# A change to a kernel

A Trainium2 kernel in Tile. Each change is traced through the code before it is run; then its result is given, and at the end why.

## The inputs

From the reference program:

~~~python
D_MODEL = 1024
BATCH = 1
SEQ = 512
DEPTH = 2
GRID_W = 64
CTX_LEN = 256
N_MIXERS = 2
N_HEADS = 8
KV_HEADS = 2
GROUP = N_HEADS // KV_HEADS
HEAD_DIM = D_MODEL // N_HEADS
Q_DIM = N_HEADS * HEAD_DIM
KV_DIM = KV_HEADS * HEAD_DIM
AXIS_DIM = HEAD_DIM // 2
AXIS_PAIRS = AXIS_DIM // 2
ROPE_THETA = 10000.0
Q_BLOCK = 128
ATTN_SCALE = 1.0 / math.sqrt(HEAD_DIM)
POOL_WINDOWS = (2, 4, 8, 16)
POOL_GROUPS = len(POOL_WINDOWS)
POOL_CH = D_MODEL // POOL_GROUPS
D_FF = 2816
CONV_W = 3
N_MOD = 6
EPS = 1e-6
kernel_name = "hybrid_attn_pool_convffn_diffusion_trunk"
_drawn_inputs = setup_inputs
def setup_inputs(seed: int = 0) -> dict:
    key = jax.random.key(seed)
    ks = jax.random.split(key, 32)
    f32 = jnp.float32
    n_attn = (DEPTH + N_MIXERS - 1) // N_MIXERS
    n_pool = DEPTH // N_MIXERS
    nrm = lambda k, shape, s: jax.random.normal(k, shape, f32) * s
    gain = lambda k, shape: 1.0 + 0.05 * jax.random.normal(k, shape, f32)
    return {
        "x": nrm(ks[0], (BATCH, SEQ, D_MODEL), 1.0),
        "c": nrm(ks[1], (BATCH, D_MODEL), 1.0),
        "ctx": nrm(ks[2], (BATCH, CTX_LEN, D_MODEL), 1.0),
        "c_ctx": nrm(ks[3], (D_MODEL,), 1.0),
        "w_mod": nrm(ks[4], (DEPTH, D_MODEL, N_MOD * D_MODEL), 0.5 * D_MODEL ** -0.5),
        "b_mod": nrm(ks[5], (DEPTH, N_MOD * D_MODEL), 0.02),
        "g_pre_mix": gain(ks[6], (DEPTH, D_MODEL)),
        "g_post_mix": gain(ks[7], (DEPTH, D_MODEL)),
        "g_pre_ffn": gain(ks[8], (DEPTH, D_MODEL)),
        "g_post_ffn": gain(ks[9], (DEPTH, D_MODEL)),
        "w_qkv": nrm(ks[10], (n_attn, D_MODEL, Q_DIM + 2 * KV_DIM), D_MODEL ** -0.5),
        "g_q": gain(ks[11], (n_attn, HEAD_DIM)),
        "g_k": gain(ks[12], (n_attn, HEAD_DIM)),
        "w_o": nrm(ks[13], (n_attn, Q_DIM, D_MODEL), Q_DIM ** -0.5),
        "w_pool": nrm(ks[14], (n_pool, POOL_GROUPS, POOL_CH, POOL_CH), POOL_CH ** -0.5),
        "b_pool": nrm(ks[15], (n_pool, POOL_GROUPS, POOL_CH), 0.02),
        "pool_scale": gain(ks[16], (n_pool, D_MODEL)),
        "w_up": nrm(ks[17], (DEPTH, D_MODEL, 2 * D_FF), D_MODEL ** -0.5),
        "conv_w": nrm(ks[18], (DEPTH, CONV_W, D_FF), CONV_W ** -0.5),
        "conv_b": nrm(ks[19], (DEPTH, D_FF), 0.02),
        "w_down": nrm(ks[20], (DEPTH, D_FF, D_MODEL), D_FF ** -0.5),
    }
def setup_inputs(seed=0):
    import zlib
    import numpy as np
    out = dict(_drawn_inputs(seed))
    spreads = {}
    factors = {'g_pre_mix': 3.556,
     'g_post_mix': 2.795,
     'g_post_ffn': 2.804,
     'g_q': 8.0,
     'g_k': 8.0,
     'b_pool': 8.0,
     'pool_scale': 4.211,
     'conv_b': 8.0}
    for name, (base, spread) in spreads.items():
        noise = np.random.default_rng([zlib.crc32(name.encode()), seed]).standard_normal(out[name].shape)
        drawn = base * np.exp(spread * noise) if base else spread * noise
        out[name] = __import__('jax').numpy.asarray(drawn.astype(out[name].dtype))
    for name, factor in factors.items():
        out[name] = (out[name] * factor).astype(out[name].dtype)
    return out
~~~

## The kernel

This version passes the check below.

~~~python
import math
from contextlib import ExitStack
import numpy as np
import concourse.bass as bass
import concourse.tile as tile
from concourse import mybir
from concourse._compat import with_exitstack
from concourse.masks import make_identity
F32 = mybir.dt.float32
F32R = mybir.dt.float32r
AF = mybir.ActivationFunctionType
ALU = mybir.AluOpType
AX = mybir.AxisListType
P = 128
D = 1024
SEQ = 512
CTX = 256
KT = D // P
TT = SEQ // P
CT = CTX // P
H = 8
KV = 2
GRP = H // KV
HD = 128
NK = SEQ + CTX
NKT = NK // P
DFF = 2816
FT = DFF // P
GRID_W = 64
THETA = 10000.0
EPS = 1e-6
SCALE = 1.0 / math.sqrt(HD)
WINDOWS = (2, 4, 8, 16)
HALO = 8
BI, BE = P + 2 * HALO, P + HALO
BW = BI + 2 * BE
NSLOT = 64
PE_TILE = 5
@with_exitstack
def trunk(ctx: ExitStack, tc: tile.TileContext, a, out: bass.AP):
    nc = tc.nc
    V, S, G, T = nc.vector, nc.scalar, nc.gpsimd, nc.tensor
    big = ctx.enter_context(tc.tile_pool(name="big", bufs=1))
    wp = ctx.enter_context(tc.tile_pool(name="wp", bufs=5))
    work = ctx.enter_context(tc.tile_pool(name="work", bufs=4))
    const = ctx.enter_context(tc.tile_pool(name="const", bufs=1))
    small = ctx.enter_context(tc.tile_pool(name="small", bufs=4))
    dram = ctx.enter_context(tc.tile_pool(name="dram", bufs=2, space=bass.MemoryType.DRAM))
    def psum_pool(name, side="left"):
        return tc.tile_pool(name=name, bufs=1, space=bass.MemoryType.PSUM, reuse_waits="tile", side=side)
    banks = ExitStack()
    psum = banks.enter_context(psum_pool("psum0"))
    bank_ = [psum.tile([P, 512], F32, name=f"b{i}") for i in range(8)]
    def bank(i):
        return bank_[i]
    start = nc.bump_sbuf(0)[0]
    nc.bump_sbuf(-start % 2048)
    base = nc.bump_sbuf(NSLOT * 2048)[0]
    assert base % 2048 == 0
    def place(name, i, shape, dt=F32R):
        return nc.alloc_sbuf_tensor_at(name, [P, *shape], dt, offset=base + int(i * 2048)).ap()
    def slots(name, i, n, dt=F32R):
        return place(name, i, (n, 512), dt)
    def flat(z):
        return z.rearrange("p a b -> p (a b)")
    def rows(name, i, n=2, dt=F32):
        return flat(slots(name, i, n, dt))
    def F(z):
        return z.bitcast(F32)
    ident = const.tile([P, P], F32, name="ident")
    make_identity(nc, ident)
    mhalf = const.tile([P, 8], F32, name="mhalf")
    G.memset(mhalf, -0.5)
    ones = const.tile([P, P], F32R, name="ones")
    one32 = slots("one32", 16, 1, F32)[:, 0, :P]
    V.memset(one32, 0.0)
    V.memset(one32[0:1, :], 1.0)
    V.memset(one32[32:33, :], 1.0)
    V.tensor_copy(ones, one32)
    gcols = const.tile([P, 4, 2, KT], F32, name="gcols")
    bmod = const.tile([P, 2, 6, KT], F32, name="bmod")
    convc = const.tile([P, 2, FT, 4], F32, name="convc")
    mods = const.tile([P, 2, 6, KT], F32, name="mods")
    cmods = const.tile([P, 2, KT], F32, name="cmods")
    Acol = const.tile([P, 2, 2, KT], F32, name="Acol")
    Acx = const.tile([P, KT], F32, name="Acx")
    Gcol = const.tile([P, 2, 2, KT], F32, name="Gcol")
    scrow = rows("scrow", 60)
    Grow = big.tile([P, D], F32, name="Grow")
    cvt = slots("cvt", 62, 2, F32)
    h32 = big.tile([P, KT, P], F32, name="h32")
    x = [big.tile([P, D], F32, name=f"x{t}") for t in range(TT)]
    def mm3(ps, lhs, rhs, first, last):
        (lh, ll), (rh, rl) = lhs, rhs
        T.matmul(ps, lh, rh, start=first, stop=False)
        T.matmul(ps, lh, rl, start=False, stop=False)
        T.matmul(ps, ll, rh, start=False, stop=last)
    def split(hi, lo, src):
        S.copy(hi, src)
        V.tensor_sub(lo, src, F(hi))
    def load_raw(src):
        raw = wp.tile([P, 1024], F32, tag="raw", name="raw", bufs=2)
        nc.sync.dma_start(out=raw, in_=src)
        return raw
    def load_w(src, n, dst=None):
        raw = load_raw(src)
        if dst is None:
            hi = wp.tile([P, 1024], F32R, tag="whi", name="whi")
            lo = wp.tile([P, 1024], F32R, tag="wlo", name="wlo")
        else:
            hi, lo = dst
        split(hi, lo, raw)
        return tuple(z.rearrange("p (a b) -> p a b", a=n) for z in (hi, lo))
    def row_tile(name):
        return work.tile([P, D], F32, tag="row", name=name)
    def power(v, n):
        r = small.tile([P, 4], F32, tag="rr", name="rr")
        G.tensor_tensor(r[:, :n], v, mhalf[:, :n], op=ALU.pow)
        return r[:, :n]
    def rstd(ss, n, dim):
        v = small.tile([P, 4], F32, tag="rv", name="rv")
        V.tensor_scalar(v[:, :n], ss, 1.0 / dim, EPS, op0=ALU.mult, op1=ALU.add)
        return power(v[:, :n], n)
    HALVES = (slice(0, 512), slice(512, D))
    def rstd_halves(halves, junk):
        ss = small.tile([P, 2], F32, tag="ss2", name="ss2")
        v = small.tile([P, 2], F32, tag="rv2", name="rv2")
        for c in range(2):
            S.activation(junk[:, HALVES[c]], halves[c], AF.Square, accum_out=ss[:, c:c + 1])
        V.tensor_scalar(v[:, 0:1], ss[:, 0:1], 1.0 / D, EPS, op0=ALU.mult, op1=ALU.add)
        V.tensor_scalar(v[:, 1:2], ss[:, 1:2], 1.0 / D, v[:, 0:1], op0=ALU.mult, op1=ALU.add)
        return power(v[:, 1:2], 1)
    def rstd_row(src, junk):
        ss = small.tile([P, 1], F32, tag="ss", name="ss")
        S.activation(junk, src, AF.Square, accum_out=ss)
        return rstd(ss, 1, D)
    mjunk = rows("mjunk", 50)
    mraw = [lambda: row_tile("mraw")]
    def mod_chunk(i, v, j):
        raw = mraw[0]()
        nc.sync.dma_start(out=raw, in_=a["w_mod"][i, v, j])
        bias = bmod[:, i, v, j:j + 1]
        V.tensor_tensor_reduce(raw, raw, scrow, 1.0, bias, ALU.mult, ALU.add, mods[:, i, v, j:j + 1])
    def mod_vector(i, v, then=None):
        def last():
            mod_chunk(i, v, KT - 1)
            if then is not None:
                then()
        return [lambda j=j: mod_chunk(i, v, j) for j in range(KT - 1)] + [last]
    def gain_col(i, n):
        V.scalar_tensor_tensor(Acol[:, i, n, :], mods[:, i, 3 * n + 1, :], 1.0, gcols[:, n, i, :],
                               op0=ALU.add, op1=ALU.mult)
    def gate_col(i, n):
        V.tensor_mul(Gcol[:, i, n, :], mods[:, i, 3 * n + 2, :], gcols[:, 2 + n, i, :])
    def to_row(dst, col):
        d = dram.tile([KT, P], F32, tag="bounce", name="bounce")
        nc.sync.dma_start(out=d.rearrange("j p -> p j"), in_=col)
        nc.sync.dma_start(out=dst, in_=d.rearrange("j p -> (j p)").unsqueeze(0).broadcast_to([P, D]))
    bg = []
    def background(n):
        for _ in range(min(n, len(bg))):
            bg.pop(0)()
    hT = slots("hT", 0, 2 * KT)
    def h_ops(sl):
        return [(hT[:, k, sl], hT[:, KT + k, sl]) for k in range(KT)]
    def halves(z):
        return [z[:, c] for c in HALVES]
    def pre_norm(t, pair, xn, A, Bc, E=V):
        r = rstd_halves(halves(x[t]), xn)
        ps = [z.rearrange("p (j s) -> p j s", s=P) for z in pair]
        sl = slice(t * P, (t + 1) * P)
        for c in range(2):
            E.tensor_scalar(xn[:, HALVES[c]], x[t][:, HALVES[c]], r, None, op0=ALU.mult)
            for j in range(4):
                f = 4 * c + j
                T.transpose(ps[c][:, j, :], xn[:, f * P:(f + 1) * P], ident)
        for c in range(2):
            for j in range(4):
                f = 4 * c + j
                if c == 0:
                    V.tensor_scalar(h32[:, f, :], ps[c][:, j, :], A[:, f:f + 1], Bc[:, f:f + 1],
                                    op0=ALU.mult, op1=ALU.add)
                else:
                    S.activation(h32[:, f, :], ps[c][:, j, :], AF.Identity, bias=Bc[:, f:f + 1], scale=A[:, f:f + 1])
        for c in range(2):
            k = slice(4 * c, 4 * c + 4)
            split(hT[:, k, sl], hT[:, KT + 4 * c:KT + 4 * c + 4, sl], h32[:, k, :])
    def post_norm(y, row, Gt, t, dst=None):
        r = rstd_halves(y, row)
        for c in range(2):
            V.tensor_mul(row[:, HALVES[c]], y[c], Gt[:, HALVES[c]])
        for c in range(2):
            xc = x[t][:, HALVES[c]]
            V.scalar_tensor_tensor(xc, row[:, HALVES[c]], r, xc, op0=ALU.mult, op1=ALU.add)
            if dst is not None:
                nc.sync.dma_start(out=dst[:, HALVES[c]], in_=xc)
    def out_proj(tiles, order, lhs, src, nk, done, each, last=4, dst=()):
        nb = nk // 2
        def block(t, c, kk, w):
            for k2 in range(2):
                k = 2 * kk + k2
                mm3(B2[t][c], lhs(k, t), (w[0][:, k2, :], w[1][:, k2, :]), k == 0, k == nk - 1)
        tail = []
        for c in range(2):
            for kk in range(nb):
                n = kk - (nb - last) if c else -1
                w = load_w(src(c, kk), 2, dst[n] if 0 <= n < len(dst) else None)
                if n >= 0:
                    tail.append((kk, w))
                else:
                    for t in (order if c == 0 and kk == 0 else tiles):
                        block(t, c, kk, w)
                each(c, kk)
        for t in tiles:
            for kk, w in tail:
                block(t, 1, kk, w)
            done(t)
    crow = row_tile("crow")
    nc.sync.dma_start(out=crow, in_=a["c"][0].broadcast_to([P, D]))
    S.activation(scrow, crow, AF.Silu)
    nc.sync.dma_start(out=bmod, in_=a["b_mod"])
    nc.sync.dma_start(out=gcols, in_=a["gcols"])
    cscrow = rows("cscrow", 48)
    mraws = [rows(f"mraw{n}", i) for n, i in enumerate((54, 56, 58, 62))]
    first = [(v, j) for j in range(KT) for v in range(2)]
    pe_raw = []
    cols = small.tile([P, KT, 2], F32, name="cols", bufs=1)
    nc.sync.dma_start(out=cols, in_=a["ccols"])
    S.activation(cols, cols, AF.Silu)
    modrow = small.tile([2, 256], F32, name="modrow", bufs=1)
    def first_load():
        raw = mraws[-len(first) % 4]
        v, j = first.pop(0)
        if j == PE_TILE:
            nc.sync.dma_start(out=raw, in_=a["w_mod0"][v])
            pe_raw.append(raw.rearrange("p (k f) -> p k f", k=4))
            if v == 1:
                m = bank(7)[0:2, 256:512]
                for k in range(KT):
                    T.matmul(m, cols[:, k, :], pe_raw[k // 4][:, k % 4, :], start=k == 0, stop=k == KT - 1)
                S.copy(modrow, m)
                mc = bank(7)[:, 256:260]
                for w in range(2):
                    T.transpose(mc[:, 2 * w:2 * w + 2], modrow[:, w * P:(w + 1) * P], ident[0:2, 0:2])
                V.tensor_add(mods[:, 0, 0:2, j], mc[:, 0:4:2], bmod[:, 0, 0:2, j])
                V.tensor_add(cmods[:, :, j], mc[:, 1:4:2], bmod[:, 0, 0:2, j])
            return
        nc.sync.dma_start(out=raw, in_=a["w_mod"][0, v, j])
        bias = bmod[:, 0, v, j:j + 1]
        V.tensor_tensor_reduce(mjunk, raw, cscrow, 1.0, bias, ALU.mult, ALU.add, cmods[:, v, j:j + 1])
        V.tensor_tensor_reduce(raw, raw, scrow, 1.0, bias, ALU.mult, ALU.add, mods[:, 0, v, j:j + 1])
    ccrow = row_tile("ccrow")
    nc.sync.dma_start(out=ccrow, in_=a["c"][1].broadcast_to([P, D]))
    S.activation(cscrow, ccrow, AF.Silu)
    first_load()
    xnT = []
    for n in range(CT + TT):
        xn = rows(f"xn{n}", 16 + 2 * n)
        if n < CT:
            src = row_tile("cx")
            nc.sync.dma_start(out=src, in_=a["ctx"][n * P:(n + 1) * P, :])
        else:
            src = x[n - CT]
            nc.sync.dma_start(out=src, in_=a["x"][(n - CT) * P:(n - CT + 1) * P, :])
        r = rstd_row(src, xn)
        S.activation(xn, src, AF.Copy, scale=r)
        xnT.append(xn)
        if n % 2 == 1:
            first_load()
    cTs = [(slots(f"cT{n}", 44 + 2 * n, 2), slots(f"c32{n}", 52 + n, 1, F32)[:, 0, :CTX]) for n in range(2)]
    hh32 = h32.rearrange("p (n a) b -> p n (a b)", n=2)
    wkv = []
    for j in range(KT):
        while first and first[0][1] <= j + 1:
            first_load()
        js = slice(j, j + 1)
        V.scalar_tensor_tensor(Acol[:, 0, 0, js], mods[:, 0, 1, js], 1.0, gcols[:, 0, 0, js], op0=ALU.add, op1=ALU.mult)
        V.scalar_tensor_tensor(Acx[:, js], cmods[:, 1, js], 1.0, gcols[:, 0, 0, js], op0=ALU.add, op1=ALU.mult)
        if j % 2 == 0:
            i = 28 + 2 * j
            wkv.append(load_w(a["w_qkv"][2, j // 2], 2, (rows(f"wkvh{j}", i, dt=F32R), rows(f"wkvl{j}", i + 2, dt=F32R))))
        f = slice(j * P, (j + 1) * P)
        for n in range(CT + TT):
            tp = bank(7)[:, n * P:(n + 1) * P] if n < CT else bank(6)[:, (n - CT) * P:(n - CT + 1) * P]
            T.transpose(tp, xnT[n][:, f], ident)
        cT, c32 = cTs[j % 2]
        h1 = hh32[:, j % 2, :]
        S.activation(h1, bank(6), AF.Identity, bias=mods[:, 0, 0, js], scale=Acol[:, 0, 0, js])
        S.activation(c32, bank(7)[:, :CTX], AF.Identity, bias=cmods[:, 0, js], scale=Acx[:, js])
        split(hT[:, j, :], hT[:, KT + j, :], h1)
        split(cT[:, 0, :CTX], cT[:, 1, :CTX], c32)
        w = (wkv[j // 2][0][:, j % 2, :], wkv[j // 2][1][:, j % 2, :])
        for n in range(CT + TT):
            if n < CT:
                lhs = [cT[:, z, n * P:(n + 1) * P] for z in range(2)]
            else:
                lhs = h_ops(slice((n - CT) * P, (n - CT + 1) * P))[j]
            mm3(bank(n), lhs, w, j == 0, j == KT - 1)
    rope = slots("rope", 44, 2, F32).rearrange("p c (t d) -> p c t d", d=HD)
    gqk = row_tile("gqk")
    ropeg = [slots(f"ropeg{n}", 56 + 2 * n, 2, F32).rearrange("p c (t d) -> p c t d", d=HD) for n in range(2)]
    def fold_rope():
        nc.sync.dma_start(out=rope, in_=a["rope"])
        nc.sync.dma_start(out=gqk[:, :HD], in_=a["g_q"].broadcast_to([P, HD]))
        nc.sync.dma_start(out=gqk[:, HD:2 * HD], in_=a["g_k"].broadcast_to([P, HD]))
        nc.sync.dma_start(out=convc, in_=a["conv"])
        V.tensor_scalar(gqk[:, :HD], gqk[:, :HD], SCALE, None, op0=ALU.mult)
        for n in (1, 0):
            gv = gqk[:, n * HD:(n + 1) * HD]
            V.tensor_mul(ropeg[n][:, 0], rope[:, 0], gv.unsqueeze(1).broadcast_to([P, TT, HD]))
            for ax in range(2):
                for hf in range(2):
                    d0, d1 = ax * 64 + hf * 32, ax * 64 + (1 - hf) * 32
                    V.tensor_mul(ropeg[n][:, 1, :, d0:d0 + 32], rope[:, 1, :, d0:d0 + 32],
                                 gv[:, d1:d1 + 32].unsqueeze(1).broadcast_to([P, TT, 32]))
    def rotate(src, n, t, nh, t1, t2):
        cos, sin = ropeg[n][:, 0, t], ropeg[n][:, 1, t]
        V.tensor_mul(t1.rearrange("p (h d) -> p h d", d=HD), src.rearrange("p (h d) -> p h d", d=HD),
                     cos.unsqueeze(1).broadcast_to([P, nh, HD]))
        s4 = src.rearrange("p (y f d) -> p y f d", f=2, d=32)
        o4 = t2.rearrange("p (y f d) -> p y f d", f=2, d=32)
        r4 = sin.rearrange("p (x f d) -> p x f d", f=2, d=32)
        for hf in range(2):
            V.tensor_mul(o4[:, :, hf, :].rearrange("p (h x) d -> p h x d", x=2),
                         s4[:, :, 1 - hf, :].rearrange("p (h x) d -> p h x d", x=2),
                         r4[:, :, hf, :].unsqueeze(1).broadcast_to([P, nh, 2, 32]))
        V.tensor_add(t1, t1, t2)
    kvg = [place(f"kv{g}", 16 + 6 * g, (4, NK)) for g in range(KV)]
    kT = [[kvg[g][:, z, :] for z in range(2)] for g in range(KV)]
    vT = [[kvg[g][:, 2 + z, :].rearrange("p (n d) -> p n d", d=HD) for z in range(2)] for g in range(KV)]
    def do_kv(n):
        ps = bank(n)
        k = ps[:, :KV * HD]
        ssk = small.tile([P, 4], F32, tag="ssk", name="ssk")
        row = row_tile("kn")
        t1, t2, kn = (row[:, i * 256:(i + 1) * 256] for i in range(3))
        for h in range(KV):
            S.activation(kn[:, h * HD:(h + 1) * HD], k[:, h * HD:(h + 1) * HD], AF.Square, accum_out=ssk[:, h:h + 1])
        r = rstd(ssk[:, :KV], KV, HD)
        vi = TT + n if n < CT else n - CT
        for g in range(KV):
            split(vT[g][0][:, vi, :], vT[g][1][:, vi, :], ps[:, (KV + g) * HD:(KV + g + 1) * HD])
        if n < CT:
            for h in range(KV):
                V.scalar_tensor_tensor(kn[:, h * HD:(h + 1) * HD], k[:, h * HD:(h + 1) * HD], r[:, h:h + 1],
                                       gqk[:, HD:2 * HD], op0=ALU.mult, op1=ALU.mult)
        else:
            rotate(k, 1, n - CT, KV, t1, t2)
            for h in range(KV):
                S.activation(kn[:, h * HD:(h + 1) * HD], t1[:, h * HD:(h + 1) * HD], AF.Copy, scale=r[:, h:h + 1])
        for g in range(KV):
            T.transpose(ps[:, g * P:(g + 1) * P], kn[:, g * HD:(g + 1) * HD], ident)
        for g in range(KV):
            split(kT[g][0][:, vi * P:(vi + 1) * P], kT[g][1][:, vi * P:(vi + 1) * P], ps[:, g * P:(g + 1) * P])
    qT = [[slots(f"qT{c}{z}", 28 + 8 * c + 4 * z, 4) for z in range(2)] for c in range(KV)]
    pT = [[place(f"pT{n}{z}", 44 + 6 * n + 3 * z, (NKT, 256)) for z in range(2)] for n in range(2)]
    def q_mm(c, t, ps, ws, ks):
        for k in ks:
            hi, lo = ws[k // 2]
            mm3(ps, h_ops(slice(t * P, (t + 1) * P))[k], (hi[:, k % 2, :], lo[:, k % 2, :]), k == 0, k == KT - 1)
    def q_done(c, t, ps):
        ssq = small.tile([P, 4], F32, tag="ssq", name="ssq")
        row = row_tile("qr")
        t1, t2 = row[:, :512], row[:, 512:]
        for h in range(4):
            S.activation(t2[:, h * HD:(h + 1) * HD], ps[:, h * HD:(h + 1) * HD], AF.Square, accum_out=ssq[:, h:h + 1])
        r = rstd(ssq, 4, HD)
        rotate(ps, 0, t, 4, t1, t2)
        for h in range(4):
            S.activation(t1[:, h * HD:(h + 1) * HD], t1[:, h * HD:(h + 1) * HD], AF.Copy, scale=r[:, h:h + 1])
        for h in range(4):
            T.transpose(ps[:, h * P:(h + 1) * P], t1[:, h * HD:(h + 1) * HD], ident)
        hi, lo = (z[:, :, t * P:(t + 1) * P] for z in qT[c])
        split(hi, lo, ps.rearrange("p (h s) -> p h s", h=4))
    fold_rope()
    QB = (6, 7, 4, 5)
    wq = [load_w(a["w_qkv"][0, kk], 2) for kk in range(4)]
    def q0_mm(t):
        q_mm(0, t, bank(QB[t]), wq, range(KT))
    q0_mm(0)
    do_kv(4)
    do_kv(5)
    q0_mm(1)
    for n in range(4):
        do_kv(n)
    q0_mm(2)
    q0_mm(3)
    for t in range(TT):
        q_done(0, t, bank(QB[t]))
    mraw[0] = lambda: wp.tile([P, 1024], F32, tag="raw", name="mraw", bufs=2)
    bg += mod_vector(0, 2, lambda: (gate_col(0, 0), to_row(Grow, Gcol[:, 0, 0, :])))
    bg += mod_vector(0, 3) + mod_vector(0, 4, lambda: gain_col(0, 1))
    banks.close()
    psum = banks.enter_context(psum_pool("psum1"))
    sc_ps = [psum.tile([P, 1024], F32, name=f"sc{i}") for i in range(2)]
    right = ExitStack()
    psum = right.enter_context(psum_pool("psum1t", "right"))
    tp_ps = [psum.tile([P, 512], F32, name=f"tp{i}") for i in range(2)]
    inner = ExitStack()
    psum = inner.enter_context(psum_pool("psum1q", "right"))
    q1_ps = [psum.tile([P, 512], F32, name=f"q1{i}") for i in range(2)]
    heads = [(g, t, hh) for g in range(KV) for t in range(TT) for hh in range(GRP)]
    p_of = {}
    tp_n = [0]
    def tp_next():
        tp_n[0] += 1
        return tp_ps[tp_n[0] % 2]
    def scores(i):
        g, t, hh = heads[i]
        ps = sc_ps[i % 2]
        ql = tuple(z[:, hh, t * P:(t + 1) * P] for z in qT[g])
        for sl in (slice(0, SEQ), slice(SEQ, NK)):
            mm3(ps[:, sl], ql, [z[:, sl] for z in kT[g]], True, True)
        nm = small.tile([P, 1], F32, tag="nm", name="nm")
        V.tensor_reduce(nm, ps[:, :NK], axis=AX.X, op=ALU.max, negate=True)
        p = row_tile("p")[:, :NK]
        sm = small.tile([P, 1], F32, tag="sm", name="sm")
        S.activation(p, ps[:, :NK], AF.Exp, bias=nm, accum_out=sm)
        ri = small.tile([P, 1], F32, tag="ri", name="ri")
        V.reciprocal(ri, sm)
        S.activation(p, p, AF.Copy, scale=ri)
        p_of[i] = p
    def values(i):
        g, t, hh = heads[i]
        p = p_of.pop(i)
        pt = pT[hh // 2]
        for n in range(2):
            tp = tp_next()[:, :3 * P]
            for kt in range(3):
                T.transpose(tp[:, kt * P:(kt + 1) * P], p[:, (3 * n + kt) * P:(3 * n + kt + 1) * P], ident)
            hi, lo = (z[:, 3 * n:3 * n + 3, (hh % 2) * P:(hh % 2 + 1) * P] for z in pt)
            split(hi, lo, tp.rearrange("p (k s) -> p k s", k=3))
        if hh % 2 == 0:
            return
        po = tp_next()[:, :256]
        for kt in range(NKT):
            mm3(po, [z[:, kt, :] for z in vT[g]], [z[:, kt, :] for z in pt], kt == 0, kt == NKT - 1)
        hi, lo = (z[:, hh - 1:hh + 1, t * P:(t + 1) * P] for z in qT[g])
        split(hi, lo, po.rearrange("p (h s) -> p h s", h=2))
    wo_dst = [None] * 5 + [(rows("wo5h", 56, dt=F32R), rows("wo5l", 58, dt=F32R)),
                           (rows("wo6h", 16, dt=F32R), rows("wo6l", 18, dt=F32R)),
                           (rows("wo7h", 20, dt=F32R), rows("wo7l", 62, dt=F32R))]
    wo, fill = [], []
    def wo_block(t, n, y_ps):
        c, kk = n // 4, n % 4
        hi, lo = wo[n]
        for k2 in range(2):
            k = 2 * kk + k2
            lhs = [z[:, k % 4, t * P:(t + 1) * P] for z in qT[k // 4]]
            mm3(y_ps[c], lhs, (hi[:, k2, :], lo[:, k2, :]), k == 0, k == KT - 1)
        if n == 7:
            row = row_tile("mixrow")
            post_norm(y_ps, row, Grow, t)
            if t == TT - 1:
                return lambda ps: pre_norm(t, ps, row, Acol[:, 0, 1], mods[:, 0, 3])
    DEPTH = 2
    PRE_NORMS = {32: (0, 1), 33: (2,)}
    for i in range(len(heads) + DEPTH):
        if i == len(heads) // 2 + DEPTH:
            inner.close()
            psum = inner.enter_context(psum_pool("psum1y", "right"))
            y_ps = [psum.tile([P, 512], F32, name=f"y{c}") for c in range(2)]
        if i < len(heads):
            scores(i)
            g, t, hh = heads[i]
            if g == 0:
                if i == 0:
                    wq = [load_w(a["w_qkv"][1, kk], 2) for kk in range(4)]
                q_mm(1, t, q1_ps[t % 2], wq, range(2 * hh, 2 * hh + 2))
                if hh == GRP - 1:
                    q_done(1, t, q1_ps[t % 2])
            elif len(wo) < 8:
                n = len(wo)
                wo.append(load_w(a["w_o"][n // 4, n % 4], 2, wo_dst[n]))
            if g == 1 or i % 2 == 1:
                background(1)
        for _ in range(min(2, len(fill))):
            fill.pop(0)(y_ps)
        for n in PRE_NORMS.get(i, ()):
            pre_norm(n, [tp_next(), tp_next()], row_tile("xn"), Acol[:, 0, 1], mods[:, 0, 3])
        if i == len(heads) + 1:
            banks.close()
            psum = banks.enter_context(psum_pool("psum2"))
            B2 = [[psum.tile([P, 512], F32, name=f"b{n}{c}") for c in range(2)] for n in range(2)]
            y3 = B2[0]
            for n in (0, 4, 1, 5, 2, 6):
                wo_block(TT - 1, n, y3)
        if i >= DEPTH:
            values(i - DEPTH)
            g, t, hh = heads[i - DEPTH]
            if g == 1 and hh == GRP - 1:
                fill += [lambda y, t=t, n=n: wo_block(t, n, y) for n in (0, 4, 1, 5, 2, 6, 3, 7)]
    last_norm = [f(y3) for f in fill[-2:]][-1]
    inner.close()
    right.close()
    psum = right.enter_context(psum_pool("psum2r", "right"))
    B2 += [[psum.tile([P, 512], F32, name=f"b{i}{c}") for c in range(2)] for i in range(2, 4)]
    B2 = B2[1:] + B2[:1]
    def up(i, aT, per_pair, between=None, mid=None, early=2):
        def mm(ps, w, sl):
            hs = h_ops(sl)
            for n in range(2):
                for k in range(KT):
                    mm3(ps[n][:, sl], (w[n][0][:, k, :], w[n][1][:, k, :]), hs[k], k == 0, k == KT - 1)
        def act(f):
            ps = B2[f % 4]
            gate, val = ps
            cc = convc[:, i, f, :]
            cv = cvt[:, f % 2, :]
            S.activation(cv, gate, AF.Identity, bias=cc[:, 3:4], scale=cc[:, 1:2])
            V.scalar_tensor_tensor(cv[:, 1:], gate[:, :SEQ - 1], cc[:, 0:1], cv[:, 1:], op0=ALU.mult, op1=ALU.add)
            V.scalar_tensor_tensor(cv[:, :SEQ - 1], gate[:, 1:], cc[:, 2:3], cv[:, :SEQ - 1],
                                   op0=ALU.mult, op1=ALU.add)
            S.activation(cv, cv, AF.Silu)
            V.tensor_mul(cv, val, cv)
            for half in range(2):
                split(aT[half][f][:, 0, :], aT[half][f][:, 1, :], cv[:, half * 256:(half + 1) * 256])
        load = lambda f: [load_w(a["w_up"][i, f, n], KT) for n in range(2)]
        ws = [load(f) for f in range(early)]
        for half in range(2):
            if half and between is not None:
                between()
            for f in range(early):
                if not half and f == 1 and mid is not None:
                    mid()
                mm(B2[f], ws[f], slice(half * 256, (half + 1) * 256))
                if half:
                    act(f)
        for f in range(early, FT):
            mm(B2[f % 4], load(f), slice(0, SEQ))
            act(f)
            per_pair(f)
    LAST = 6
    EARLY = FT - 2 * LAST
    def gated(name):
        at = lambda h, f: 16 + (2 * f + h if f < EARLY else 2 * EARLY + 2 * LAST * h + f - EARLY)
        return [[place(f"{name}_{h}_{f}", at(h, f), (2, 256)) for f in range(FT)] for h in range(2)]
    a0 = gated("a0")
    mraw[0] = lambda: row_tile("mraw")
    bg += mod_vector(0, 5, lambda: (gate_col(0, 1), to_row(Grow, Gcol[:, 0, 1, :])))
    bg += mod_vector(1, 0) + mod_vector(1, 1, lambda: gain_col(1, 0))
    bg += mod_vector(1, 2, lambda: gate_col(1, 0))
    bg += mod_vector(1, 3) + mod_vector(1, 4, lambda: gain_col(1, 1))
    bg += mod_vector(1, 5, lambda: gate_col(1, 1))
    up(0, a0, lambda f: background(2), lambda: last_norm(B2[3]))
    Gm1 = flat(cvt)
    wpl_dst = [[rows(f"wpl{n}{z}", i + 2 * z, dt=F32R) for z in range(2)] for n, i in enumerate((16, 20))]
    Arow, Brow = rows("Arow", 24), rows("Brow", 26)
    bandt = rows("band", 28, 4)[:, :4 * BW].rearrange("p (g b) -> p g b", g=4)
    hTp = [[slots(f"hTp{n}{z}", (32, 44)[n] + 4 * z, 4) for z in range(2)] for n in range(2)]
    wtail = [tuple(rows(f"wtail{n}{z}", 4 * n + 2 * z, dt=F32R) for z in range(2)) for n in range(4)]
    bp = rows("bp", 60, dt=F32R)
    wpl, hx, mixrow = [], [], []
    def pool_bias():
        ps, b = row_tile("psr"), row_tile("bpr")
        nc.sync.dma_start(out=ps, in_=a["pool_scale"].broadcast_to([P, D]))
        V.memset(b, 0.0)
        nc.sync.dma_start(out=b[0:1, :], in_=a["b_pool"])
        nc.sync.dma_start(out=b[32:33, :], in_=a["b_pool"])
        V.tensor_mul(b[0:33, :], b[0:33, :], ps[0:33, :])
        S.copy(bp, b)
        V.tensor_sub(bp[32:33, :], b[32:33, :], F(bp[32:33, :]))
        return ps
    def pool_weights(ps):
        for kk in range(2):
            raw = load_raw(a["w_pool"][kk])
            V.tensor_mul(raw, raw, ps)
            hi, lo = wpl_dst[kk]
            split(hi, lo, raw)
            wpl.append(tuple(z.rearrange("p (g e) -> p g e", g=4) for z in (hi, lo)))
    def band(half, s, groups=range(4)):
        at = s * P - half * 256
        lo, hi = max(at - HALO, 0), min(at + P + HALO, 256)
        if s == 0 or s == TT - 1:
            b0 = BI + (0 if s == 0 else BE)
        else:
            b0 = lo - (at - HALO)
        for g in groups:
            if at == 256 and g == 0:
                continue
            ps = B2[2 * half + g // 2][g % 2].rearrange("p (k s) -> p k s", k=2)
            for k in range(2):
                f = slice((2 * g + k) * P, (2 * g + k + 1) * P)
                T.matmul(ps[:, k, lo:hi], hx[s][:, f], bandt[:, g, b0:b0 + hi - lo],
                         start=at == 0 and k == 0, stop=False, skip_group_check=True)
    def pooled(half):
        hi, lo = (z.rearrange("p a (j s) -> p (a j) s", s=256) for z in hTp[half])
        for g in range(4):
            ps = B2[2 * half + g // 2][g % 2].rearrange("p (k s) -> p k s", k=2)
            split(hi[:, 2 * g:2 * g + 2, :], lo[:, 2 * g:2 * g + 2, :], ps)
    def mix(t):
        hi, lo = (z.rearrange("p a (j s) -> p (a j) s", s=256) for z in hTp[t // 2])
        sl = slice(t % 2 * P, (t % 2 + 1) * P)
        for g in range(4):
            y = B2[t][g // 2][:, (g % 2) * 256:(g % 2 + 1) * 256]
            for k in range(2):
                j = 2 * g + k
                mm3(y, (hi[:, j, sl], lo[:, j, sl]), (wpl[k][0][:, g, :], wpl[k][1][:, g, :]), k == 0, False)
            T.matmul(y, ones, bp[:, g * 256:(g + 1) * 256], start=False, stop=True)
        row = row_tile("mixrow")
        post_norm(B2[t], row, Gm1, t)
        mixrow.append(row)
    def mixed(t):
        pre_norm(t, B2[t], mixrow[t], Acol[:, 1, 1], mods[:, 1, 3], G)
    def after_ffn0(t):
        if t == 1:
            nc.sync.dma_start(out=bandt, in_=a["band"])
        h = row_tile("hx") if t < 2 else rows(f"hx{t}", 40 + 2 * (t - 2))
        post_norm(B2[t], h, Grow, t)
        r = rstd_halves(halves(x[t]), h)
        for c in HALVES:
            V.tensor_mul(h[:, c], x[t][:, c], Arow[:, c])
        for c in HALVES:
            V.scalar_tensor_tensor(h[:, c], h[:, c], r, Brow[:, c], op0=ALU.mult, op1=ALU.add)
        hx.append(h)
        if t == 1:
            band(0, 0)
            band(0, 1)
        if t == 2:
            band(0, 2)
            pooled(0)
            for s in (2, 1):
                band(1, s, (0, 1))
        if t == TT - 1:
            mix(0)
            mix(1)
            for s in (2, 1):
                band(1, s, (2, 3))
            band(1, 3)
            pooled(1)
            mixed(0)
            mixed(1)
            mix(2)
            mix(3)
    ps_row = []
    def each0(c, kk):
        background(2)
        if c == 0 and kk == 8:
            background(100)
        if c == 0 and kk == 10:
            to_row(Gm1, Gcol[:, 1, 0, :])
            ps_row.append(pool_bias())
        if c == 1 and kk == FT // 2 - LAST:
            to_row(Arow, Acol[:, 1, 0, :])
            to_row(Brow, mods[:, 1, 0, :])
            pool_weights(ps_row[0])
    def down(i, aT, done, each, last, dst=()):
        def lhs(k, t):
            return [aT[t // 2][k][:, z, t % 2 * P:(t % 2 + 1) * P] for z in range(2)]
        out_proj(range(TT), (2, 3, 0, 1), lhs, lambda c, kk: a["w_down"][i, c, kk], FT, done, each, last, dst)
    down(0, a0, after_ffn0, each0, LAST, wtail)
    a1 = gated("a1")
    up(1, a1, lambda f: None, mid=lambda: (mixed(2), mixed(3)))
    to_row(Grow, Gcol[:, 1, 1, :])
    def finish(t):
        row = row_tile("outrow")
        post_norm(B2[t], row, Grow, t, out[t * P:(t + 1) * P, :])
    down(1, a1, finish, lambda c, kk: None, 4)
    banks.close()
    right.close()
def _constants():
    f = np.float32
    rows = SEQ // GRID_W
    pairs = HD // 4
    r = np.repeat(np.arange(rows, dtype=f), GRID_W)
    c = np.tile(np.arange(GRID_W, dtype=f), rows)
    iv = (f(THETA) ** (-np.arange(pairs, dtype=f) / f(pairs))).astype(f)
    ang = np.stack([r[:, None] * iv, c[:, None] * iv], axis=1).astype(f)
    cos, sin = np.cos(ang), np.sin(ang)
    C = np.stack([cos, cos], axis=2).reshape(TT, P, HD)
    Sn = np.stack([-sin, sin], axis=2).reshape(TT, P, HD)
    rope = np.ascontiguousarray(np.stack([C, Sn]).transpose(2, 0, 1, 3)).astype(f)
    t = np.arange(SEQ)
    band = np.zeros((P, 4, BW), f)
    for g, w in enumerate(WINDOWS):
        lo, hi = np.clip(t - w // 2, 0, SEQ), np.clip(t + (w - w // 2), 0, SEQ)
        m = ((t[:, None] >= lo) & (t[:, None] < hi)).astype(f) * (f(1.0) / (hi - lo).astype(f))
        e = m - np.eye(SEQ, dtype=f)
        band[:, g, :BI] = e[P:2 * P, P - HALO:2 * P + HALO]
        band[:, g, BI:BI + BE] = e[:P, :BE]
        band[:, g, BI + BE:] = e[SEQ - P:, SEQ - BE:]
    return rope, band
def _layout(x, c, ctx, c_ctx, w_mod, b_mod, g_pre_mix, g_post_mix, g_pre_ffn, g_post_ffn,
            w_qkv, g_q, g_k, w_o, w_pool, b_pool, pool_scale, w_up, conv_w, conv_b, w_down):
    n = np.ascontiguousarray
    col = lambda v: v.reshape(*v.shape[:-1], KT, P)
    rope, band = _constants()
    m = {
        "x": x.reshape(SEQ, D),
        "ctx": ctx.reshape(CTX, D),
        "ccols": np.stack([c.reshape(KT, P), c_ctx.reshape(KT, P)]).transpose(2, 1, 0),
        "c": np.stack([c.reshape(1, D), c_ctx.reshape(1, D)]),
        "gcols": col(np.stack([g_pre_mix, g_pre_ffn, g_post_mix, g_post_ffn])).transpose(3, 0, 1, 2),
        "w_mod": w_mod.reshape(2, D, 6, KT, P).transpose(0, 2, 3, 4, 1),
        "w_mod0": w_mod[0].reshape(2, 4, P, 6, KT, P)[:, :, :, :2, PE_TILE].transpose(0, 2, 1, 3, 4).reshape(2, P, 1024),
        "b_mod": b_mod.reshape(2, 6, KT, P).transpose(3, 0, 1, 2),
        "g_q": g_q.reshape(1, HD),
        "g_k": g_k.reshape(1, HD),
        "w_qkv": w_qkv.reshape(4, 2, P, 3, 512).transpose(3, 0, 2, 1, 4).reshape(3, 4, P, 1024),
        "w_o": w_o.reshape(4, 2, P, 2, 512).transpose(3, 0, 2, 1, 4).reshape(2, 4, P, 1024),
        "w_pool": w_pool.reshape(4, 2, P, 256).transpose(1, 2, 0, 3).reshape(2, P, 1024),
        "b_pool": b_pool.reshape(1, D),
        "pool_scale": pool_scale.reshape(1, D),
        "w_up": w_up.reshape(2, KT, P, 2, FT, P).transpose(0, 4, 3, 2, 1, 5).reshape(2, FT, 2, P, KT * P),
        "conv": np.concatenate([conv_w, conv_b[:, None, :]], axis=1).reshape(2, 4, FT, P).transpose(3, 0, 2, 1),
        "w_down": w_down.reshape(2, FT // 2, 2, P, 2, 512).transpose(0, 4, 1, 3, 2, 5).reshape(2, 2, FT // 2, P, 1024),
        "rope": rope,
        "band": band,
    }
    return {k: n(v) for k, v in m.items()}
def kernel(**inputs):
    import concourse.bacc as bacc
    from concourse.bass_utils import run_bass_kernel_spmd
    nc = bacc.Bacc("TRN2", target_bir_lowering=False, num_devices=1, dynamic_dma_scratch_size=1024)
    arrays, aps = {}, {}
    for name, v in _layout(**{k: np.asarray(v) for k, v in inputs.items()}).items():
        arrays[f"in_{name}"] = v
        aps[name] = nc.dram_tensor(f"in_{name}", v.shape, mybir.dt.from_np(v.dtype), kind="ExternalInput").ap()
    out = nc.dram_tensor("out_x", (SEQ, D), F32, kind="ExternalOutput").ap()
    with tile.TileContext(nc) as tc:
        trunk(tc, aps, out)
    r = run_bass_kernel_spmd(nc, [arrays], core_ids=[0])
    return r.results[0]["out_x"].reshape(1, SEQ, D)
~~~

## The check

Each version is built for the chip and then run in the instruction-level simulator with its race detector on. The run must end, and the outputs must be finite and agree with the reference within bounds. A version can fail by a data race, a semaphore race, a deadlock, NaN or inf, wrong values, a read of memory that it has not written, or a refusal by the build. The simulator fills memory that was never written with NaN and refuses most reads of bytes that still belong to an earlier tile. Tile gives a tile its slot at its first write; tiles of one tag take their slots in the order in which the code first writes them, while other ready work may be reordered; a deadlock over slots is found when the kernel is built.

## Change 1, to the kernel above

~~~diff
--- before.py
+++ after.py
@@ -165,12 +165,12 @@
         return [(hT[:, k, sl], hT[:, KT + k, sl]) for k in range(KT)]
     def halves(z):
         return [z[:, c] for c in HALVES]
-    def pre_norm(t, pair, xn, A, Bc, E=V):
+    def pre_norm(t, pair, xn, A, Bc, h32=h32):
         r = rstd_halves(halves(x[t]), xn)
         ps = [z.rearrange("p (j s) -> p j s", s=P) for z in pair]
         sl = slice(t * P, (t + 1) * P)
         for c in range(2):
-            E.tensor_scalar(xn[:, HALVES[c]], x[t][:, HALVES[c]], r, None, op0=ALU.mult)
+            V.tensor_scalar(xn[:, HALVES[c]], x[t][:, HALVES[c]], r, None, op0=ALU.mult)
             for j in range(4):
                 f = 4 * c + j
                 T.transpose(ps[c][:, j, :], xn[:, f * P:(f + 1) * P], ident)
@@ -481,7 +481,8 @@
         if i == len(heads) + 1:
             banks.close()
             psum = banks.enter_context(psum_pool("psum2"))
-            B2 = [[psum.tile([P, 512], F32, name=f"b{n}{c}") for c in range(2)] for n in range(2)]
+            W2 = [psum.tile([P, 1024], F32, name=f"b{n}") for n in range(2)]
+            B2 = [[z[:, :512], z[:, 512:]] for z in W2]
             y3 = B2[0]
             for n in (0, 4, 1, 5, 2, 6):
                 wo_block(TT - 1, n, y3)
@@ -494,8 +495,9 @@
     inner.close()
     right.close()
     psum = right.enter_context(psum_pool("psum2r", "right"))
-    B2 += [[psum.tile([P, 512], F32, name=f"b{i}{c}") for c in range(2)] for i in range(2, 4)]
-    B2 = B2[1:] + B2[:1]
+    W2 += [psum.tile([P, 1024], F32, name=f"b{i}") for i in range(2, 4)]
+    W2 = W2[1:] + W2[:1]
+    B2 = [[z[:, :512], z[:, 512:]] for z in W2]
     def up(i, aT, per_pair, between=None, mid=None, early=2):
         def mm(ps, w, sl):
             hs = h_ops(sl)
@@ -530,10 +532,131 @@
             mm(B2[f % 4], load(f), slice(0, SEQ))
             act(f)
             per_pair(f)
+    SPLIT = 4
+    def up7(i, a32, mid, tail, early=2):
+        def act(f, gate):
+            cc = convc[:, i, f, :]
+            cv = a32[f]
+            S.activation(cv, gate, AF.Identity, bias=cc[:, 3:4], scale=cc[:, 1:2])
+            V.scalar_tensor_tensor(cv[:, 1:], gate[:, :SEQ - 1], cc[:, 0:1], cv[:, 1:], op0=ALU.mult, op1=ALU.add)
+            V.scalar_tensor_tensor(cv[:, :SEQ - 1], gate[:, 1:], cc[:, 2:3], cv[:, :SEQ - 1],
+                                   op0=ALU.mult, op1=ALU.add)
+            S.activation(cv, cv, AF.Silu)
+        def plain(f, w, sl):
+            hs = h_ops(sl)
+            for n in range(2):
+                for k in range(KT):
+                    mm3(B2[f % 4][n][:, sl], (w[n][0][:, k, :], w[n][1][:, k, :]), hs[k], k == 0, k == KT - 1)
+        def plain_act(f):
+            gate, val = B2[f % 4]
+            act(f, gate)
+            V.tensor_mul(a32[f], val, a32[f])
+        load = lambda f: [load_w(a["w_up"][i, f, n], KT) for n in range(2)]
+        ws = [load(f) for f in range(early)]
+        for f in range(early):
+            if f == 1:
+                mid()
+            plain(f, ws[f], slice(0, 256))
+        for f in range(early):
+            plain(f, ws[f], slice(256, 512))
+            plain_act(f)
+        half = (slice(0, 256), slice(256, 512))
+        b32 = [[hall[:, 4 * k:4 * k + 4, half[t]] for t in range(2)] for k in range(2)]
+        direct = lambda k, t: tuple(hT[:, 8 * z + 4 * k:8 * z + 4 * k + 4, half[t]] for z in range(2))
+        own = [[place(f"own{i}{n}{z}", 36 + 4 * n + 2 * z, (4, 256)) for z in range(2)] for n in range(3)]
+        z1, z2 = h32.rearrange("p (n a) b -> p n (a b)", n=4), place(f"z2{i}", 62, (4, 256), F32)
+        V.tensor_sub(z1, b32[0][0], b32[0][1])
+        split(*own[0], z1)
+        V.scalar_tensor_tensor(z2, z1, -1.0, b32[1][1], op0=ALU.mult, op1=ALU.subtract)
+        split(*own[1], z2)
+        V.tensor_sub(b32[0][1], b32[1][1], b32[0][1])
+        split(*own[2], b32[0][1])
+        for f in range(early, SPLIT):
+            plain(f, load(f), slice(0, SEQ))
+            plain_act(f)
+        V.scalar_tensor_tensor(z1, z2, -1.0, b32[1][0], op0=ALU.mult, op1=ALU.subtract)
+        t4 = direct(0, 1)
+        split(*t4, z1)
+        B = {1: direct(0, 0), 2: direct(1, 0), 3: direct(1, 1), 4: t4, 5: own[0], 6: own[1], 7: own[2]}
+        raws = [(rows(f"upg{i}{n}", g), rows(f"upv{i}{n}", v)) for n, (g, v) in enumerate(((26, 28), (30, 32), (34, 60)))]
+        sums = [rows(f"ups{i}{n}", 62 + n, 1) for n in range(2)]
+        h0, h1 = HALVES
+        W = {}
+        def pair(src):
+            hi = wp.tile([P, 1024], F32R, tag="whi", name="whi")
+            lo = wp.tile([P, 1024], F32R, tag="wlo", name="wlo")
+            split(hi, lo, src)
+            return [tuple(z[:, h].rearrange("p (a b) -> p a b", a=4) for z in (hi, lo)) for h in (h0, h1)]
+        def weights(f):
+            g, v = raws[(f - SPLIT) % 3]
+            w3 = sums[f % 2]
+            for n, z in enumerate((g, v)):
+                nc.sync.dma_start(out=z, in_=a["w_up"][i, f, n])
+            w = {}
+            w[1], w[2] = pair(g)
+            V.tensor_add(w3, g[:, h0], v[:, h0])
+            V.tensor_add(v[:, h0], v[:, h0], v[:, h1])
+            V.tensor_add(g[:, h0], g[:, h0], v[:, h0])
+            V.tensor_add(g[:, h1], g[:, h1], g[:, h0])
+            w[6], w[3] = pair(g)
+            w[5], w[4] = pair(v)
+            z = wp.tile([P, 1024], F32R, tag="raw", name="w3", bufs=2)
+            split(z[:, h0], z[:, h1], w3)
+            w[7] = tuple(z[:, h].rearrange("p (a b) -> p a b", a=4) for h in (h0, h1))
+            W[f] = w
+        A = [B2[2][0], B2[2][1], B2[3][0], B2[3][1]]
+        rows_of = {}
+        def prod(ps, f, n, first):
+            for k in range(4):
+                T_, W_ = B[n], W[f][n]
+                lhs, rhs = [z[:, k, :] for z in W_], [z[:, k, :] for z in T_]
+                last = k == 3
+                T.matmul(ps, lhs[0], rhs[0], start=first and k == 0, stop=False, skip_group_check=True)
+                T.matmul(ps, lhs[0], rhs[1], start=False, stop=False, skip_group_check=True)
+                T.matmul(ps, lhs[1], rhs[0], start=False, stop=last, skip_group_check=True)
+        for f in range(SPLIT, FT + 1):
+            g = f - 1 if f > SPLIT else None
+            new = f < FT
+            if new:
+                if f == SPLIT:
+                    weights(f)
+                row = row_tile("gates")
+                rows_of[f] = (row[:, :512], row[:, 512:768])
+                af, bc = A[(f - SPLIT) % 4], W2[f % 2]
+                prod(af[:, :256], f, 1, True)
+                S.copy(row[:, 0:256], af[:, :256])
+            if g is not None:
+                ag, bg_ = A[(g - SPLIT) % 4], W2[g % 2]
+                gate, s5 = rows_of.pop(g)
+                prod(ag[:, :256], g, 7, False)
+                V.tensor_add(ag[:, 256:], ag[:, :256], s5)
+            if new:
+                prod(bc[:, :256], f, 2, True)
+            if g is not None:
+                prod(bg_[:, 512:768], g, 3, False)
+                g2 = gate.rearrange("p (a b) -> p a b", a=2)
+                V.tensor_add(g2, bg_.rearrange("p (a b) -> p a b", a=2)[:, :, :256], g2)
+                act(g, gate)
+            if new:
+                prod(af[:, :256], f, 6, False)
+                S.copy(row[:, 256:512], af[:, :256])
+            if g is not None:
+                prod(ag[:, :256], g, 4, False)
+                V.scalar_tensor_tensor(a32[g], ag, -1.0, a32[g], op0=ALU.mult, op1=ALU.mult)
+                W.pop(g)
+            if new:
+                prod(bc[:, 512:768], f, 5, True)
+                S.copy(row[:, 512:768], bc[:, 512:768])
+            if f + 1 < FT:
+                weights(f + 1)
+            if f >= FT - 3:
+                tail(f - FT + 3)
     LAST = 6
     EARLY = FT - 2 * LAST
+    def gated_slot(h, f):
+        return 16 + (EARLY * (1 - h) + f if f < EARLY else 2 * EARLY + 2 * LAST * h + f - EARLY)
     def gated(name):
-        at = lambda h, f: 16 + (2 * f + h if f < EARLY else 2 * EARLY + 2 * LAST * h + f - EARLY)
+        at = gated_slot
         return [[place(f"{name}_{h}_{f}", at(h, f), (2, 256)) for f in range(FT)] for h in range(2)]
     a0 = gated("a0")
     mraw[0] = lambda: row_tile("mraw")
@@ -544,6 +667,7 @@
     bg += mod_vector(1, 5, lambda: gate_col(1, 1))
     up(0, a0, lambda f: background(2), lambda: last_norm(B2[3]))
     Gm1 = flat(cvt)
+    hall = slots("hall", 52, KT, F32)
     wpl_dst = [[rows(f"wpl{n}{z}", i + 2 * z, dt=F32R) for z in range(2)] for n, i in enumerate((16, 20))]
     Arow, Brow = rows("Arow", 24), rows("Brow", 26)
     bandt = rows("band", 28, 4)[:, :4 * BW].rearrange("p (g b) -> p g b", g=4)
@@ -601,7 +725,7 @@
         post_norm(B2[t], row, Gm1, t)
         mixrow.append(row)
     def mixed(t):
-        pre_norm(t, B2[t], mixrow[t], Acol[:, 1, 1], mods[:, 1, 3], G)
+        pre_norm(t, B2[t], mixrow[t], Acol[:, 1, 1], mods[:, 1, 3], hall[:, :, t * P:(t + 1) * P])
     def after_ffn0(t):
         if t == 1:
             nc.sync.dma_start(out=bandt, in_=a["band"])
@@ -644,18 +768,26 @@
             to_row(Arow, Acol[:, 1, 0, :])
             to_row(Brow, mods[:, 1, 0, :])
             pool_weights(ps_row[0])
-    def down(i, aT, done, each, last, dst=()):
+    def down(i, aT, done, each, last, dst=(), order=(2, 3, 0, 1)):
         def lhs(k, t):
             return [aT[t // 2][k][:, z, t % 2 * P:(t % 2 + 1) * P] for z in range(2)]
-        out_proj(range(TT), (2, 3, 0, 1), lhs, lambda c, kk: a["w_down"][i, c, kk], FT, done, each, last, dst)
+        out_proj(range(TT), order, lhs, lambda c, kk: a["w_down"][i, c, kk], FT, done, each, last, dst)
     down(0, a0, after_ffn0, each0, LAST, wtail)
+    a32 = [place(f"a32{f}", gated_slot(1, f), (512,), F32) for f in range(FT)]
     a1 = gated("a1")
-    up(1, a1, lambda f: None, mid=lambda: (mixed(2), mixed(3)))
+    def split_pair(n):
+        for f in range(2 * n, min(2 * n + 2, FT)):
+            for half in range(2):
+                split(a1[half][f][:, 0, :], a1[half][f][:, 1, :], a32[f][:, half * 256:(half + 1) * 256])
+    up7(1, a32, lambda: (mixed(2), mixed(3)), split_pair)
     to_row(Grow, Gcol[:, 1, 1, :])
     def finish(t):
         row = row_tile("outrow")
         post_norm(B2[t], row, Grow, t, out[t * P:(t + 1) * P, :])
-    down(1, a1, finish, lambda c, kk: None, 4)
+    def each1(c, kk):
+        if c == 0 and 4 + kk < FT // 2:
+            split_pair(4 + kk)
+    down(1, a1, finish, each1, 4, order=(3, 0, 2, 1))
     banks.close()
     right.close()
 def _constants():
~~~

### Trace

1. Hunks in order.
- `pre_norm`: parameter `E` becomes `h32=h32`; the scaling of `xn` is now always on `V`.
- PSUM: two-bank tiles `W2`, with `B2` as their 512-column halves, rotated as before.
- New `up7` with `SPLIT = 4`: seven products per feature tile; tags `whi`, `wlo`, `raw`, `row`; slots 26-47 and 60-63.
- `gated_slot`: new slots for f < 10.
- `hall` at slots 52-59; `mixed` writes its float32 there.
- `down` takes `order`; `a32`, `split_pair`, `each1`; `up7` replaces the second `up`.

2. PSUM space. When `psum2` opens, the four left banks of `sc` are closed, and `tp` plus `y` hold four right banks. `W2` takes 2 x 2 banks. After `right.close()` another 2 x 2 fit. `W2[1:] + W2[:1]` gives the same rotation as before, and `last_norm(B2[3])` still gets the tile that `y3` used. Each `B2[t][c]` is one bank, so mm outputs stay in one bank. Eight banks exactly.

3. Slots of `gated_slot`, EARLY = 10: h=1 early 16-25, h=0 early 26-35, h=0 late 36-47, h=1 late 48-59. For layer 0, could `wpl_dst` (16-23), Arow 24, Brow 26 or the band (28-31) overwrite live a0? Weights and rows are written at `kk == FT // 2 - LAST`, which is 5, after c=1 blocks kk 0..4 read k 0..9. The band comes at t=1. Late slots are unchanged; `hTp[0]` (32-39), written at t=2, hits only h=0 tiles, whose readers t=0,1 are already issued. No live tile is hit.

4. `hall` at 52-59 overlays a0 h=1, f 14..21. Its first write is `mixed(0)`, inside `after_ffn0(3)`, after every tail block of t=3. Neighbours then live: hTp[1] 44-51, bp 60-61. None overlaps. `mixed(2), mixed(3)` run in `mid()` before any read through `b32`, so all 512 columns are written.

5. Names. `h32` as a default is bound when `pre_norm` is defined, after `h32` exists. `hall` is assigned before `up7` is called. `z1` is `h32` viewed as [P,4,256]; the last `pre_norm` on plain `h32` was `last_norm`.

6. Is the algebra right? Call the halves of gate weights G0,G1, of value weights V0,V1, and of h by k-half and token-half B11,B12,B21,B22.
- `z1` = B11-B12 (B[5]). `z2` = -z1-B22 = B12-B11-B22 (B[6]). `b32[0][1]` = B22-B12 (B[7]). Second `z1` = -z2-B21 = B22-B12+B11-B21 (B[4]).
- `weights`: w1=G0, w2=G1, w7=G0+V0 (taken before the in-place edits), w5=V0+V1, w6=G0+V0+V1, w3=G1+G0+V0+V1, w4=V1.
- Gate, first tokens: G0B11+G1B21, from P1+P2. Correct.
- Gate, second tokens: P1+P6+P5+P3. The B11 terms are G0-(G0+V0+V1)+(V0+V1)=0. B12: (G0+V0+V1)-(V0+V1)=G0. B22: -(G0+V0+V1)+(G1+G0+V0+V1)=G1. Correct.
- Value, first: P1+P6+P7+P4. B11: G0-(G0+V0+V1)+V1=-V0. B12: (G0+V0+V1)-(G0+V0)-V1=0. B22: -(G0+V0+V1)+(G0+V0)+V1=0. B21: -V1. It is the negated value, and the final op multiplies by -1.0.
- Value, second: P1+P6+P7+P5. B11: -V0-V1+V0+V1=0. B12: (G0+V0+V1)-(G0+V0)-(V0+V1)=-V0. B22: -(G0+V0+V1)+(G0+V0)=-V1. Negated too. Correct.

7. Is any h operand destroyed early? `split(*t4, z1)` overwrites B12 in `hT`. `plain` for f=2,3 reads all of `hT` and is issued before it; the first two f are earlier still. B[1], B[2], B[3] lie in other quarters. `z2` (62-63) overlays Gm1, whose last reader is `mix(3)`; `sums` reuse 62 and 63 after z2's last read. `own` at 36-47 overlays dead hTp and hx.

8. Run the loop. f=4: `weights(4)`; `af`=B2[2][0], `bc`=W2[0]; P1 starts bank `af`, is copied, P2 starts bank 0 of `bc`; P6 adds to `af`, copied; P5 starts bank 1 of `bc`, copied. f=5: `ag`=B2[2][0] gets P7 with `start=False`; `V` writes `ag[:, 256:]`; P3 adds at `bg_[:, 512:768]`; P4 adds at `ag[:, :256]`.
Could a start clear the bits of a sum still open? The Trainium skill's PSUM page says that a first matmul clears the bits of its whole bank. New starts at f=5 are in B2[2][1] and W2[1], different banks. `A` returns to a bank after four steps, W2 after two; the previous user ends one step later, at the final product (after P4) and the `g2` add respectively. Within a bank only one range is accumulated, so its bits remain set; the skill also says VectorE writes do not change them.

9. Order between PE, S and V on a bank, for example the copy of P1 and then P6, is read then write of one tile, which Tile orders by bank. VectorE ops `V.tensor_add(ag[:, 256:], ag[:, :256], s5)`, the `g2` add and the final product each have just one PSUM tensor input, and all writes there are float32. `g2` reads columns 0-255 and 512-767, both written by P2 and P5+P3.

10. Tag capacity. Each `weights` takes three `whi`/`wlo` of 5. Number f-1: 0,1,2; f: 3,4,5; f+1: 6,7,8. Tiles 6, 7 and 8 reuse the slots of 1 (w6/w3), 2 (w5/w4) and 3 (w1/w2), all last read in step f. All readers precede `weights(f + 1)`. `raw` with two buffers: w7 of f+1 replaces that of f-1, read in step f. `row` with four: a gates row lives two steps. At f=22 there is no new row and `weights` is not called. No cycle over slots appears.

11. Raw slots: 26-29, 30-33, and 34-35 with 60-61. `weights(19)` uses the first trio member, 20 the second, 21 the third. tail(0) at f=19 writes a1[0] at 26,27; tail(1) at f=20 28,29; tail(2) at f=21 30,31; tail(3) at f=22 32,33. Each range's final `weights` was issued before. `each1` then splits n=4..10, f 8..21: 34,35 and 36-47, after the last product that reads `own`.

12. Does `split_pair` destroy its source? a1[1][f] shares the slot of a32[f]. half 0 goes elsewhere first. half 1: the copy puts hi in columns 0-255 from 256-511; the subtraction writes lo onto its own input with equal addresses. No shifted overlap, so the two-port hazard does not arise. Block kk=4+m reads what `each1(0, m)` split, issued earlier; kk 0..3 come from tails 0..3. The a32 writes at 52-59 begin with f=14, after the last `hall` read.

13. Precision: the seven-product form adds some float32 cancellation error, with each operand still in hi/lo and three matmuls. The bounds are not printed, so this is the residual doubt.

14. No fault was found. The riskiest accesses are the in-place split of a32 into a1[1] and the overwrite of B12 by `split(*t4, z1)`; the half-0-first loop closes the first, and the loop `for f in range(early, SPLIT)` placed ahead closes the second. The forecast is a pass, with tolerance the main risk.

Verdict before the run: it passes the check (chance of passing: 85 in 100).

### Result

The version passed the check. It also gave the right result on a Trainium2 chip.

## Why change 1 passed

A near version read memory that it had not written, or went out of bounds:

~~~text
RuntimeError: Attempt to read data for sbuf tensor a1_0_0_5684 (id: 767) accessed memory that's potentially conflicting with
  - upg12_6167 (line 61, id: 852)
~~~

From that version to this one:

~~~diff
--- before.py
+++ after.py
@@ -579,7 +579,7 @@
         split(*t4, z1)
         B = {1: direct(0, 0), 2: direct(1, 0), 3: direct(1, 1), 4: t4, 5: own[0], 6: own[1], 7: own[2]}
-        raws = [(rows(f"upg{i}{n}", g), rows(f"upv{i}{n}", v)) for n, (g, v) in enumerate(((30, 32), (34, 60), (26, 28)))]
+        raws = [(rows(f"upg{i}{n}", g), rows(f"upv{i}{n}", v)) for n, (g, v) in enumerate(((26, 28), (30, 32), (34, 60)))]
         sums = [rows(f"ups{i}{n}", 62 + n, 1) for n in range(2)]
-        h0, h1 = half0, half1 = (slice(0, 512), slice(512, 1024))
+        h0, h1 = HALVES
         W = {}
         def pair(src):
~~~

The place where this could most easily break is the reuse of slots 26-35 while `up7` is still loading weights. `gated_slot(0, f)` gives 26 + f for f below 10, so a1[0][0] is slot 26, and `tail(0)` splits a1[0][0] and a1[0][1] into slots 26 and 27 at the end of trip 19.

With `raws[(f - SPLIT) % 3]`, `weights(19)`, `weights(20)` and `weights(21)` take trio members 0, 1 and 2. Each is issued at the end of the preceding trip: 18, 19 and 20.

In this version, member 0 is (26, 28). Its last load precedes `tail(0)` in trip 19 and `tail(1)` in trip 20. Member 1, (30, 32), is last loaded in trip 19, before `tail(2)` and `tail(3)` in trips 21 and 22. Member 2, (34, 60), is last loaded in trip 20, and slots 34 and 35 are written only by `split_pair(4)` in `each1`.

The near version had (26, 28) as member 2. So `weights(21)`, in trip 20, loaded `upg12` over a1[0][0] one trip after it was split. The message names exactly `a1_0_0` and `upg12`; the refused reader is likely a matmul of the second `down`. The `h0, h1` line gives the same slices in both versions.

The deciding rule is the check's: most reads of bytes now held by another tile are refused.

The trace in hindsight. The forecast was right. Step 11 decides it: "weights(19) uses the first trio member, 20 the second, 21 the third", set against tails in trips 19 to 22 and `each1` for slots 34 and 35. Recounted, each final load precedes the split into its slots. Step 14 ranks other accesses as riskiest, but step 11 had already closed this one.



The result settles step 13's doubt about tolerance: the seven-product form stays within the bounds, in the simulator and on the chip. Step 13 rested on bounds that are not printed.

To carry over. When fixed slots rotate among loads in a loop and the loop's last trips begin writing results into those slots, compute which rotation member each last load takes and check that it is issued before the first result written there.
